# Two-layer encoder: window attention, pooling, dense feed-forward and expert feed-forward

A Trainium2 kernel in raw Bass, and a series of changes to it. Each change is traced through the code, then its result is given.

Each layer normalises the tokens, transposes them, runs a mixing stage of window attention and pooled means, and then a feed-forward stage, which is dense in layer 0 and routed to experts in layer 1. The sync queue streams weight blocks through a ring of three slots. The Scalar engine copies each half block to a high part, the Vector engine subtracts to get the low part, and the Tensor engine adds three products of the parts in PSUM. In mixing, eight groups pass through `scores`, `add_bias`, `exps`, `normalise`, `turn`, `probs_out` and `values` on the Tensor, Vector and Scalar engines, with the remaining projection fills interleaved, while Pool builds bias tables and part of the window means. Beyond the program order of each queue, the order between instructions, on one engine or across engines, comes from counting semaphores such as `half_done`, `fill_dve` and `prob_ready`.

## The inputs

The reference program's inputs, by name, type and shape:

~~~text
x: float32 [1, 256, 1024]
mix_norm_pre: float32 [2, 1024]
mix_norm_post: float32 [2, 1024]
ffn_norm_pre: float32 [2, 1024]
ffn_norm_post: float32 [2, 1024]
w_in: float32 [2, 1024, 2048]
pool_w: float32 [2, 4, 128, 128]
pool_scale: float32 [2, 512]
na_rpb: float32 [2, 16, 15, 31]
w_out: float32 [2, 1024, 1024]
dense_w_gate: float32 [1, 1024, 4096]
dense_w_up: float32 [1, 1024, 4096]
dense_w_down: float32 [1, 4096, 1024]
moe_router: float32 [1, 1024, 8]
moe_w_gate: float32 [1, 8, 1024, 3584]
moe_w_up: float32 [1, 8, 1024, 3584]
moe_w_down: float32 [1, 8, 3584, 1024]
~~~

## The kernel

This version passes the check below. Parts that the changes do not touch are left out, as marked.

~~~python
from contextlib import ExitStack
import concourse.bass as bass
from concourse import mybir
from concourse.alu_op_type import AluOpType as ALU
ACT = mybir.ActivationFunctionType
AX = mybir.AxisListType
F32 = mybir.dt.float32
F32R = mybir.dt.float32r
I32 = mybir.dt.int32
P = 128
D = 1024
DT = D // P
S = 256
NT = S // P
DEPTH = 2
C4 = 512
C2 = 256
HEADS = 16
HD = 32
ROWS, COLS = 4, 64
QC = 32
WIN = 40
WIN0 = 24
KWIN = 16
RPB_H, RPB_R = 15 * 31, 31
RW = 3 * RPB_H + 3 * RPB_R + (WIN - 1) + 8 + 1
MASKED = -1e30
EPS = 1e-6
POOL_PAD = 8
FE = 3584
DBLOCKS = 4096 // C4
EBLOCKS = FE // C4
NE = 8
CAP = 80
EXTRA = 2 * S // (CAP + 1)
ITEMS = NE + EXTRA
GROUPS = 8
RING = 3
STAGE = 3
MIX_LOADS = 6
DENSE_LOADS = 3 * DBLOCKS
PER_ITEM = 3 * EBLOCKS
MOE0 = 2 * MIX_LOADS + DENSE_LOADS
assert PER_ITEM % RING == 0 and 2 * PER_ITEM % STAGE == 0 and 2 * MOE0 % STAGE == 0
def ffn_order(blocks):
    order = [("gate", 0), ("up", 0)]
    for b in range(1, blocks):
        order += [("gate", b), ("down", b - 1), ("up", b)]
    return order + [("down", blocks - 1)]
DENSE = ffn_order(DBLOCKS)
EXPERT = ffn_order(EBLOCKS)
EXPERT[-3:] = [EXPERT[-2], EXPERT[-3], EXPERT[-1]]
K_ID, K_TRI, K_ONE = 0, P, 2 * P
K_IOTA = 3 * P
K_MASK = K_IOTA + CAP
K_EDGE = K_MASK + 2 * WIN
K_LT = K_EDGE + 64
K_EPS = K_LT + 64
K_ALL = K_EPS + 1
def mixing_first_load(layer):
    return layer * (MIX_LOADS + DENSE_LOADS)
def hybrid_encoder(nc, x, mix_pre, mix_post, ffn_pre, ffn_post, w_in, pool_w, pool_scale, rpb,
                   w_out, d_gate, d_up, d_down, router, e_gate, e_up, e_down, consts, out):
    with ExitStack() as ctx:
        def sem(name):
            return ctx.enter_context(nc.semaphore(name))
        plan_top = [-(-nc.sbuf_base // 32) * 32]
        def sb(name, shape, dt=F32, over=None, skip=0):
            size = 4
            for n in shape[1:]:
# ... lines 71 to 148 left out
        def query_order(ap):
            v = ap.rearrange("p (r b c) -> p r b c", b=2, r=ROWS)
            a = [list(d) for d in v.ap]
            return bass.AP(v.tensor, v.offset + QC - 1, a[:-1] + [[-1, QC]])
        def token_order(ap):
            v = ap.rearrange("p (n c) -> p n c", c=QC)
            a = [list(d) for d in v.ap]
            return bass.AP(v.tensor, v.offset + QC - 1, a[:-1] + [[-1, QC]])
        def pt(k):
            t = pt01 if k < 2 else pt23
            return t[:, k % 2, :].rearrange("p (k m q) -> p k m q", k=2, m=4)
        def columns_half(ap, c):
            return ap.rearrange("p (t n) -> p t n", t=DT)[:, :, c * C2:(c + 1) * C2]
        def halves(seq, rows_first):
            out_ = []
            for c in range(2):
                n = 2 * seq + c
                src = ring[:, seq % RING, :]
                hi, lo = w_hi[:, n % STAGE, :], w_lo[:, n % STAGE, :]
                if rows_first:
                    out_.append((src[:, c * 8 * C2:(c + 1) * 8 * C2], hi, lo))
                else:
                    out_.append((columns_half(src, c), hi.rearrange("p (t n) -> p t n", t=DT),
                                 lo.rearrange("p (t n) -> p t n", t=DT)))
            return out_
        def rows_first(seq):
            j = seq % (MIX_LOADS + DENSE_LOADS)
            return 4 <= j < MIX_LOADS or (j >= MIX_LOADS and DENSE[j - MIX_LOADS][0] == "down")
        pa, pb, pc, pd = (ctx.enter_context(nc.psum_tensor(n, [P, 2 * C4], F32)) for n in ("pa", "pb", "pc", "pd"))
        w_landed = [sem(f"w_landed{i}") for i in range(RING)]
        hi_ready = sem("hi_ready")
        split_ready = sem("split_ready")
        half_done = sem("half_done")
        cst_landed = sem("cst_landed")
        x_landed = sem("x_landed")
        rows_landed = sem("rows_landed")
        poolw_landed = sem("poolw_landed")
        gpre_landed = sem("gpre_landed")
        gpost_landed = sem("gpost_landed")
        router_landed = sem("router_landed")
        rwords_landed = [[sem(f"rwords_landed{layer}_{i}") for i in range(2)] for layer in range(DEPTH)]
        bias_part = sem("bias_part")
        cols_tp = sem("cols_tp")
        cols_ready = sem("cols_ready")
        squares = sem("squares")
        rms_pre = sem("rms_pre")
        hs_ready = sem("hs_ready")
        hs_tp = sem("hs_tp")
        hT_hi_ready = sem("hT_hi_ready")
        hT_ready = sem("hT_ready")
        fill_act = sem("fill_act")
        fill_dve = sem("fill_dve")
        qk_done = sem("qk_done")
        scored = sem("scored")
# ... lines 203 to 210 left out
        pool_step = sem("pool_step")
        delta_ready = sem("delta_ready")
        delta_dve_ready = sem("delta_dve_ready")
        pmix_done = sem("pmix_done")
# ... lines 215 to 257 left out
        def load_rwords(eng, layer, quarter):
            n = 4 * layer + quarter
            first = layer * HEADS * RPB_H + 4 * quarter * RPB_H + 7 * RPB_R + RPB_R // 2 - 8
            if n >= 2:
                eng.wait_ge(bias_part, 2 * (n - 1))
            for r in range(ROWS):
                src = bass.AP(rpb.tensor, first - RPB_R * r - (QC - 1), [[1, QC], [1, RW]])
                eng.dma_start(rwords[n % 2][QC * r:QC * (r + 1), :], src).then_inc(
                    rwords_landed[layer][quarter % 2], 16)
        def window_delta(eng, link, layer, g, bufs):
            w = 2 << g
            src, n = uT[:, g, :], S + 2 * POOL_PAD
            for k in range(g + 1):
                n -= 1 << k
                dst = bufs[k % 2]
                link(eng.tensor_tensor(dst[:, 0:n], src[:, 0:n], src[:, (1 << k):(1 << k) + n], ALU.add))
                src = dst
            at = POOL_PAD - w // 2
            mean = src[:, at:at + S]
            link(eng.tensor_scalar(mean, mean, 1.0 / w, None, ALU.mult))
            ends = bass.AP(src, mean.offset, [list(mean.ap[0]), [S - 8, 2], [1, 8]])
            link(eng.tensor_tensor(ends, ends, edge[:, g], ALU.mult))
            return eng.tensor_tensor(delta[:, g, :], mean, uT[:, g, POOL_PAD:POOL_PAD + S], ALU.subtract)
        MH = 2 * MOE0
        PH = 2 * PER_ITEM
        block = ctx.enter_context(nc.Block())
        @block.sync
        def _(sp):
            sp.dma_start(h[:, :, :], x[0].rearrange("(t p) n -> p t n", p=P)).then_inc(x_landed, 16)
            sp.dma_start(cst[:, :], consts).then_inc(cst_landed, 16)
            def load(seq, src, tiles):
                if seq >= RING:
                    sp.wait_ge(split_ready, 2 * (seq - RING) + 2)
                dst = ring[:, seq % RING, :].rearrange("p (t n) -> p t n", t=tiles)
                sp.dma_start(dst, src).then_inc(w_landed[seq % RING], 16)
            def by_tile(w):
                return w.rearrange("(t p) n -> p t n", p=P)
            for layer in range(DEPTH):
                s0 = mixing_first_load(layer)
                wi, wo = by_tile(w_in[layer]), by_tile(w_out[layer])
                for j, c in enumerate((1, 2, 3, 0)):
                    load(s0 + j, wi[:, :, c * C4:(c + 1) * C4], DT)
                    if layer == 0:
                        load_rwords(sp, 0, j)
                load(s0 + 4, wo[:, 4:8, :], 4)
                load(s0 + 5, wo[:, 0:4, :], 4)
                if layer == 0:
# ... lines 305 to 311 left out
            def load_item(i, expert):
                views = {n: w[0, bass.ds(expert, 1)].rearrange("e (t p) n -> p (e t) n", p=P)
                         for n, w in (("gate", e_gate), ("up", e_up), ("down", e_down))}
                for j, (what, b) in enumerate(EXPERT):
                    src = views[what]
                    src = src[:, 4 * b:4 * b + 4, :] if what == "down" else src[:, :, b * C4:(b + 1) * C4]
                    n = 4 if what == "down" else DT
                    sp.wait_ge(split_ready, i * PH + MH + 2 * (j - RING) + 2)
                    sp.dma_start(ring[:, (MOE0 + j) % RING, :].rearrange("p (t n) -> p t n", t=n), src).then_inc(
                        w_landed[(MOE0 + j) % RING], 16)
            with sp.Fori(0, NE) as e:
                load_item(e, e)
            sp.wait_ge(plan_ready, 1)
            extra = sp.value_load(plan[0:1, 7:8], min_val=0, max_val=EXTRA)
            with sp.Fori(0, EXTRA) as n:
                with sp.If(n < extra):
                    expert = sp.value_load(plan[0:1, bass.ds(n, 1)], min_val=0, max_val=NE - 1)
                    load_item(n + NE, expert)
            for t in range(NT):
                sp.wait_ge(h_ready, 2 * 3 + t + 1)
                sp.dma_start(out[0, t * P:(t + 1) * P, :], h[:, t, :]).then_inc(out_landed, 16)
            sp.wait_ge(out_landed, 16 * NT)
        @block.gpsimd
        def _(pool):
            steps = [0]
            def link(ins):
                steps[0] += 1
                ins.then_inc(pool_step, 1)
                pool.wait_ge(pool_step, steps[0])
            def load_gpre(n):
                src = (mix_pre if n % 2 == 0 else ffn_pre)[n // 2]
                if n:
                    pool.wait_ge(hs_ready, 2 * n)
                pool.dma_start(gpre[:, :], src.partition_broadcast(P)).then_inc(gpre_landed, 16)
            def load_gpost(n):
                src = (mix_post if n % 2 == 0 else ffn_post)[n // 2]
                if n:
                    pool.wait_ge(h_ready, 2 * n)
                pool.dma_start(gpost[:, :], src.partition_broadcast(P)).then_inc(gpost_landed, 16)
# ... lines 351 to 353 left out
                    pool.wait_ge(rwords_landed[layer][quarter % 2], 64 * (quarter // 2 + 1))
                    for b in range(2):
                        at = rwords[n % 2][:, 8 - 8 * b:]
                        words = bass.AP(at.tensor, at.offset,
                                        [list(at.ap[0]), [RPB_H, 4], [RPB_R, ROWS], [1, WIN]])
                        m = mask[:, b, :].unsqueeze(1).unsqueeze(1).broadcast_to([P, 4, ROWS, WIN])
                        pool.tensor_tensor(biasv[:, 4 * quarter:4 * quarter + 4, b], words, m, ALU.add).then_inc(
                            bias_part, 1)
                    if layer and quarter < 2:
                        load_rwords(pool, layer, quarter + 2)
            def window_means(layer):
                pool.wait_ge(fill_act, 4 * layer + 4)
                for g in range(2):
                    window_delta(pool, link, layer, g, (win_a, win_b)).then_inc(delta_ready, 1)
                    pool.wait_ge(delta_ready, 2 * layer + g + 1)
            def plan_items():
                def f(c, n):
                    return rt[:, c:c + n]
                def te(ap):
                    return ap.rearrange("p (t e) -> p t e", t=NT)
                gates, pos, cnt = f(80, 16), f(96, 16), f(112, 8)
                extras, base, inc, tmp8 = f(120, 8), f(128, 8), f(136, 8), f(216, 8)
                rho, slots, item, tmp = f(144, 16), f(160, 16), f(176, 16), f(192, 16)
                row = f(208, 8)
                big = f(256, 64).rearrange("p (e f) -> p e f", e=NE)
                def sum_last(dst, src, n):
                    while n > 2:
                        n //= 2
                        lo, hi = (src[..., 0:n], src[..., n:2 * n])
                        link(pool.tensor_tensor(lo, lo, hi, ALU.add))
                    link(pool.tensor_tensor(dst, src[..., 0:1], src[..., 1:2], ALU.add))
                pool.wait_ge(slots_ready, 1)
                link(pool.tensor_scalar(extras, cnt, CAP + 0.5, None, ALU.is_gt))
                link(pool.tensor_scalar(rho, pos, CAP - 0.5, None, ALU.is_gt))
                k = 2
                while k * CAP < S:
                    link(pool.tensor_scalar(tmp8, cnt, k * CAP + 0.5, None, ALU.is_gt))
                    link(pool.tensor_tensor(extras, extras, tmp8, ALU.add))
                    link(pool.tensor_scalar(tmp, pos, k * CAP - 0.5, None, ALU.is_gt))
                    link(pool.tensor_tensor(rho, rho, tmp, ALU.add))
                    k += 1
                link(pool.tensor_tensor(big, before, extras.unsqueeze(1).broadcast_to([P, NE, NE]), ALU.mult))
                sum_last(base.unsqueeze(2), big, NE)
                link(pool.tensor_tensor(inc, base, extras, ALU.add))
                link(pool.tensor_scalar(slots, rho, -float(CAP), 1.0, ALU.mult, ALU.add))
                link(pool.tensor_tensor(slots, slots, pos, ALU.add))
                link(pool.tensor_tensor(te(item), te(rho), base.unsqueeze(1).broadcast_to([P, NT, NE]), ALU.add))
                link(pool.tensor_scalar(tmp, rho, 0.5, None, ALU.is_gt))
                link(pool.tensor_tensor(item, item, tmp, ALU.mult))
                own = f(256, 16)
                for n in range(EXTRA):
                    for src, dst in ((slots, item_pos), (gates, item_gate)):
                        link(pool.tensor_scalar(own, item, float(n + 1), None, ALU.is_equal))
                        link(pool.tensor_tensor(own, own, src, ALU.mult))
                        sum_last(dst[:, :, NE + n:NE + n + 1], te(own), NE)
                    link(pool.tensor_scalar(tmp8, inc, n + 0.5, None, ALU.is_lt))
                    sum_last(row[:, n:n + 1], tmp8, NE)
                link(pool.tensor_scalar(item_pos[:, :, NE:ITEMS], item_pos[:, :, NE:ITEMS], -1.0, None, ALU.add))
                if EXTRA < 7:
                    link(pool.memset(row[:, EXTRA:7], 0.0))
                link(pool.tensor_scalar(row[:, 0:7], row[:, 0:7], float(NE - 1), None, ALU.min))
                link(pool.tensor_copy(row[:, 7:8], inc[:, 7:8]))
                for a, pad in ((item_pos, -1.0), (item_gate, 0.0)):
                    link(pool.memset(a[:, :, ITEMS], pad))
                pool.tensor_copy(plan[0:1, :], row[0:1, :]).then_inc(plan_ready, 1)
            load_gpre(0)
            pool.dma_start(rows[:, :], pool_scale.rearrange("l (t p) -> (l t) p", p=P)).then_inc(rows_landed, 16)
            link(pool.memset(uT[:, :, :], 0.0))
            for layer in range(DEPTH):
# ... lines 423 to 449 left out
        def _(pe):
            mm = pe.matmul
            def product(dst, still, moving, start, stop):
                mm(dst, still[0], moving[0], start=start, stop=False)
                mm(dst, still[0], moving[1], start=False, stop=False)
                return mm(dst, still[1], moving[0], start=False, stop=stop)
            def split_half(n, item=None):
                pe.wait_ge(split_ready, n + 1 if item is None else item * PH + n + 1)
                return w_hi[:, n % STAGE, :], w_lo[:, n % STAGE, :]
            def transposes(n):
                for t in range(NT):
                    pe.wait_ge(hs_ready, 2 * n + t + 1)
                    bank = (pc, pd)[t]
                    for dt in range(DT):
                        ins = pe.transpose(bank[:, dt * P:(dt + 1) * P], hs[:, t, dt * P:(dt + 1) * P], ident)
                        if dt % 4 == 3:
                            ins.then_inc(hs_tp, 1)
                pe.wait_ge(hT_ready, 4 * (n + 1))
            def mixing(layer):
                h0 = 2 * mixing_first_load(layer)
                def fill(f, part):
                    if part == 0 and f >= 2:
                        pe.wait_ge((fill_act, fill_dve)[f % 2], 4 * layer + f // 2)
                    parts = [w.rearrange("p (t n) -> p t n", t=DT) for w in split_half(h0 + f)]
                    dst = pc[:, (f % 2) * C4 + part * C2:(f % 2) * C4 + (part + 1) * C2]
                    for dt in range(DT):
                        tok = (hT_hi[:, dt, :], hT_lo[:, dt, :])
                        if f in (4, 5):
                            still = [a[:, part * P:(part + 1) * P] for a in tok]
                            moving = [w[:, dt, :] for w in parts]
                        else:
                            still = [w[:, dt, part * P:(part + 1) * P] for w in parts]
                            moving = tok
                        ins = product(dst, still, moving, dt == 0, dt == DT - 1)
                    if part == 1:
                        ins.then_inc(half_done, 1)
                def scores(g):
                    b, rho = g // 4, g % 4
                    if g == 0:
                        pe.wait_ge(fill_act, 4 * layer + 2)
                        pe.wait_ge(fill_dve, 4 * layer + 2)
                    else:
                        pe.wait_ge(scored, GROUPS * layer + g)
                    rows32 = slice(HD * rho, HD * (rho + 1))
                    for m in range(4):
                        q = qT[rows32, m, b * P:(b + 1) * P]
                        k = kT[rows32, m, :].rearrange("p (r c) -> p r c", r=ROWS)[:, :, WIN0 * b:WIN0 * b + WIN]
                        ins = mm(pa[:, m * 256:m * 256 + ROWS * WIN], q, k, start=True, stop=True)
                    ins.then_inc(qk_done, 1)
                def turn(g):
                    pe.wait_ge(prob_ready, GROUPS * layer + g + 1)
                    if g or layer:
                        pe.wait_ge(pt_dve, GROUPS * layer + g)
                        pe.wait_ge(pt_act, GROUPS * layer + g)
                    for kt in range(2):
                        for m in range(4):
                            ins = pe.transpose(pb[:, kt * C4 + m * P:kt * C4 + (m + 1) * P],
                                               prob[:, g % 2, m, 2 * kt:2 * kt + 2, :].rearrange("p i j -> p (i j)"),
                                               ident)
                        ins.then_inc((tp0_done, tp1_done)[kt], 1)
                def values(g):
                    b, rho = g // 4, g % 4
                    pe.wait_ge(pt_dve, GROUPS * layer + g + 1)
                    pe.wait_ge(pt_act, GROUPS * layer + g + 1)
                    if g == 0:
                        pe.wait_ge(fill_act, 4 * layer + 3)
                        pe.wait_ge(fill_dve, 4 * layer + 3)
                    for m in range(4):
                        c = (4 * m + rho) * HD
                        for kt in range(2):
                            ins = mm(pd[HD * rho:HD * (rho + 1), b * C4 + m * P:b * C4 + (m + 1) * P],
                                     vv[:, kt, c:c + HD], pt(g % 4)[:, kt, m, :], start=kt == 0, stop=kt == 1)
                    ins.then_inc(pv_done, 1)
                def project(half, src):
                    parts = [w.rearrange("p (t n) -> p t n", t=2) for w in split_half(h0 + 8 + half)]
                    def products(et, t):
                        e = 2 * (half % 2) + et
                        still = [a[:, e, t * P:(t + 1) * P] for a in src]
                        for j in range(2):
                            ins = product((pa, pb)[t][:, j * C4:(j + 1) * C4], still,
                                          [w[:, et, j * C4:(j + 1) * C4] for w in parts],
                                          half == 0 and et == 0, half == 3 and et == 1)
                        return ins
                    if half < 3:
                        for et in range(2):
                            for t in range(NT):
                                ins = products(et, t)
                    else:
                        products(0, 0)
                        products(1, 0).then_inc(tile0_done, 1)
                        products(0, 1)
                        ins = products(1, 1)
                    ins.then_inc(half_done, 1)
                for f in range(4):
                    fill(f, 0)
                    fill(f, 1)
                if layer == 0:
                    pe.wait_ge(rows_landed, 16)
                    pe.transpose(pb[:, 0:8], rows[:, :], ident[0:8, 0:8]).then_inc(cols_tp, 1)
                    pe.wait_ge(cols_ready, 1)
                for g in range(GROUPS):
                    scores(g)
                    fill(4 + g // 2, g % 2)
                    if g:
                        turn(g - 1)
                    if g == 4:
                        values(0)
                        values(1)
                    elif g == 5:
                        values(2)
                        values(3)
                    elif g > 5:
                        values(g - 2)
                turn(7)
                values(6)
                values(7)
                pe.wait_ge(yaT_ready, 2 * (layer + 1))
                project(0, (yaT_hi, yaT_lo))
                pe.wait_ge(poolw_landed, 16 * (layer + 1))
                pe.wait_ge(fill_act, 4 * layer + 4)
                pe.wait_ge(fill_dve, 4 * layer + 4)
                pe.wait_ge(delta_ready, 2 * (layer + 1))
                pe.wait_ge(delta_dve_ready, 2 * (layer + 1))
                for g in range(4):
                    ins = mm(pc[:, g * S:(g + 1) * S], poolw[:, g, :], delta[:, g, :], start=True, stop=True)
                ins.then_inc(pmix_done, 1)
                project(1, (yaT_hi, yaT_lo))
                pe.wait_ge(ypT_ready, layer + 1)
                project(2, (ypT_hi, ypT_lo))
                project(3, (ypT_hi, ypT_lo))
            def dense():
                h0 = 2 * MIX_LOADS
                for j, (what, b) in enumerate(DENSE):
                    for c in range(2):
                        parts = split_half(h0 + 2 * j + c)
                        if what == "down":
                            parts = [w.rearrange("p (t n) -> p t n", t=2) for w in parts]
                            pe.wait_ge(dhid_ready, 2 * b + c + 1)
                            for t in range(NT):
                                for f in range(2):
                                    still = [a[:, 2 * c + f, t * P:(t + 1) * P] for a in (dhid_hi, dhid_lo)]
                                    for n in range(2):
                                        ins = product((pa, pb)[t][:, n * C4:(n + 1) * C4], still,
                                                      [w[:, f, n * C4:(n + 1) * C4] for w in parts],
                                                      b == 0 and c == 0 and f == 0,
# ... lines 595 to 597 left out
                        else:
# ... lines 599 to 602 left out
                            for f in range(2):
                                for dt in range(DT):
                                    ins = product(bank[:, f * S:(f + 1) * S], [w[:, dt, f * P:(f + 1) * P] for w in parts],
                                                  (hT_hi[:, dt, :], hT_lo[:, dt, :]), dt == 0, dt == DT - 1)
                        ins.then_inc(half_done, 1)
            def routing():
# ... lines 609 to 624 left out
                mm(pb[:, C4 + 2 * NE:C4 + 3 * NE], ones, sel[:, 0], start=True, stop=False)
                mm(pb[:, C4 + 2 * NE:C4 + 3 * NE], ones, sel[:, 1], start=False, stop=True).then_inc(count_done, 1)
            def gather(i):
                pe.wait_ge(pick_ready, i + 1)
# ... lines 629 to 649 left out
            def expert_pass(i):
# ... lines 651 to 659 left out
                for j, (what, b) in enumerate(EXPERT):
# ... lines 661 to 690 left out
                    if (what, b) == ("up", 0):
                        for t in range(NT):
                            ins = pe.transpose(pb[0:CAP, C4 + t * P:C4 + (t + 1) * P], gpick[:, t, :], ident)
                        ins.then_inc(spread_tp, 1)
                    if (what, b) == ("down", 2):
# ... lines 696 to 712 left out
            with pe.Fori(0, EXTRA) as n:
                with pe.If(n < extra):
                    expert_pass(n + NE)
            for t in range(NT):
                combine(extra + NE, t)
        @block.scalar
        def _(act):
            counts = {"split": 0, "squares": 0}
            def split_to(n):
                while counts["split"] < n:
                    k = counts["split"]
                    seq, c = k // 2, k % 2
                    if c == 0:
                        act.wait_ge(w_landed[seq % RING], 16 * (seq // RING + 1))
                    if k >= STAGE:
                        act.wait_ge(half_done, k - STAGE + 1)
                    src, hi, _ = halves(seq, rows_first(seq))[c]
                    act.activation(hi, src, ACT.Copy).then_inc(hi_ready, 1)
                    counts["split"] += 1
            def rms(dst, src, c):
                counts["squares"] += 1
                s = st[:, c:c + 1]
                act.activation(dst, src, ACT.Square, accum_out=s).then_inc(squares, 1)
                act.wait_ge(squares, counts["squares"])
                return act.activation(s, s, ACT.Sqrt, scale=1.0 / D, bias=cst[:, K_EPS:K_EPS + 1])
# ... lines 738 to 750 left out
            def post_norm(n, value):
                act.preload_act_table(ACT.Sqrt)
                for t in range(NT):
                    if n == 3:
                        act.wait_ge(facc_done, value + 2 * t + 2)
                    elif t == 0:
                        act.wait_ge(tile0_done, n + 1)
                    else:
                        act.wait_ge(half_done, value)
                    src = facc[:, t, :] if n == 3 else (pa, pb)[t][:, :]
                    rms(hs[:, t, :], src, 8 + 2 * n + t).then_inc(rms_post, 1)
            def mixing(layer):
                h0 = 2 * mixing_first_load(layer)
                def fill_q():
                    act.wait_ge(half_done, h0 + 1)
                    for m in range(2):
                        dst = qT[:, m, :].rearrange("p (b r c) -> p r b c", b=2, r=ROWS)
                        ins = act.activation(dst, query_order(pc[:, m * S:(m + 1) * S]), ACT.Copy, scale=HD ** -0.5)
                    ins.then_inc(fill_act, 1)
                def fill(f, dst):
                    act.wait_ge(half_done, h0 + f + 1)
                    act.activation(dst, pc[:, 0:C4].rearrange("p (a n) -> p a n", a=2), ACT.Copy).then_inc(fill_act, 1)
                def exps(g):
                    b = g // 4
                    act.wait_ge(negmax_ready, GROUPS * layer + g + 1)
                    for m in range(4):
                        p = prob[:, g % 2, m, :, WIN0 * b:WIN0 * b + WIN]
                        ins = act.activation(p, p, ACT.Exp, bias=negmax[:, g % 2, m:m + 1],
                                             accum_out=sums[:, g % 2, m:m + 1])
                    ins.then_inc(exp_done, 1)
                def probs_out(g):
                    act.wait_ge(tp1_done, GROUPS * layer + g + 1)
                    if g >= 4:
                        act.wait_ge(pv_done, GROUPS * layer + g - 3)
                    act.activation(pt(g % 4)[:, 1], pb[:, C4:2 * C4].rearrange("p (m q) -> p m q", m=4),
                                   ACT.Copy).then_inc(pt_act, 1)
                act.preload_act_table(ACT.Exp)
                split_to(h0 + 3)
                fill_q()
                split_to(h0 + 5)
                fill(2, kT[:, 0:2, :])
                split_to(h0 + 6)
                for g in range(GROUPS):
                    exps(g)
                    if g:
                        probs_out(g - 1)
                    if g == 1:
                        fill(4, vv[:, :, 0:C2])
                    if g == 5:
                        fill(6, uT[:, 0:2, POOL_PAD:POOL_PAD + S])
                    if g % 2:
                        split_to(h0 + 7 + g // 2)
                probs_out(7)
                for b in range(2):
                    if b:
                        split_to(h0 + 11)
                    act.wait_ge(pv_done, GROUPS * layer + 4 * (b + 1))
                    dst = yaT_hi[:, :, :].rearrange("p e (r c) -> p (e r) c", r=ROWS)[:, :, QC * b:QC * (b + 1)]
                    act.activation(dst, token_order(pd[:, b * C4:(b + 1) * C4]), ACT.Copy).then_inc(yaT_hi_ready, 1)
                if layer:
                    act.wait_ge(router_landed, 16)
                    act.activation(router_hi[:, :, :], router_sb[:, :, :], ACT.Copy).then_inc(router_hi_ready, 1)
                else:
                    act.wait_ge(cols_ready, 1)
                act.wait_ge(pmix_done, layer + 1)
                for g in range(4):
                    c = 4 * layer + g
                    ins = act.activation(ypT_hi[:, g, :], pc[:, g * S:(g + 1) * S], ACT.Copy, scale=cols[:, c:c + 1])
                ins.then_inc(ypT_hi_ready, 1)
                split_to(h0 + 14 if layer == 0 else h0 + 12)
            def dense():
                h0 = 2 * MIX_LOADS
# ... lines 823 to 837 left out
            def expert_split(i, k):
                seq, c = MOE0 + k // 2, k % 2
                if c == 0:
                    act.wait_ge(w_landed[seq % RING], i * (16 * PER_ITEM // RING) + 16 * (seq // RING + 1))
                act.wait_ge(half_done, i * PH + MH + k - STAGE + 1)
                src, hi, _ = halves(seq, EXPERT[k // 2][0] == "down")[c]
# ... lines 844 to 850 left out
            def tokens_gathered(i):
                act.wait_ge(gather_done, i + 1)
                act.activation(xnat[0:CAP, C4:2 * C4], pa[0:CAP, C4:2 * C4], ACT.Copy).then_inc(xnat_act, 1)
            def expert_pass(i, first, last):
# ... lines 855 to 862 left out
                def hidden_turned(b):
                    act.wait_ge(eT_tp, i * EBLOCKS + b + 1)
                    act.activation(eT_hi[:, b % 2].rearrange("p f n -> p (f n)"), pb[:, 0:4 * CAP],
                                   ACT.Copy).then_inc(eT_hi_ready, 1)
                for j, (what, b) in enumerate(EXPERT):
                    for c in range(2):
# ... lines 869 to 879 left out
                        if (what, b, c) == ("up", 0, 1):
                            act.wait_ge(spread_tp, i + 1)
                            act.activation(spread[0:CAP, :], pb[0:CAP, C4:C4 + S], ACT.Copy).then_inc(spread_ready, 1)
                        if (what, b, c) == ("down", 2, 1):
                            tokens_gathered(i + 1)
# ... lines 885 to 920 left out
        def _(dve):
            counts = {"step": 0, "split": 0}
            def link(ins):
                counts["step"] += 1
                ins.then_inc(dve_step, 1)
                dve.wait_ge(dve_step, counts["step"])
            def split_to(n):
                while counts["split"] < n:
                    k = counts["split"]
                    dve.wait_ge(hi_ready, k + 1)
                    src, hi, lo = halves(k // 2, rows_first(k // 2))[k % 2]
                    dve.tensor_tensor(lo, src, hi.bitcast(F32), ALU.subtract).then_inc(split_ready, 1)
                    counts["split"] += 1
            def rms_inverse(c):
                link(dve.reciprocal(st[:, c:c + 1], st[:, c:c + 1]))
            def pre_norm(n):
# ... lines 937 to 942 left out
                for t in range(NT):
                    for k in range(2):
                        dve.wait_ge(hT_hi_ready, 4 * n + 2 * t + k + 1)
                        part = (slice(None), slice(4 * k, 4 * k + 4), slice(t * P, (t + 1) * P))
                        dve.tensor_tensor(hT_lo[part],
                                          (pc, pd)[t][:, k * C4:(k + 1) * C4].rearrange("p (a n) -> p a n", a=4),
                                          hT_hi[part].bitcast(F32), ALU.subtract).then_inc(hT_ready, 1)
            def post_norm(n):
                dve.wait_ge(gpost_landed, 16 * (n + 1))
# ... lines 952 to 958 left out
            def mixing(layer):
                h0 = 2 * mixing_first_load(layer)
                def fill_q():
                    dve.wait_ge(half_done, h0 + 2)
                    for m in range(2, 4):
                        dst = qT[:, m, :].rearrange("p (b r c) -> p r b c", b=2, r=ROWS)
                        ins = dve.tensor_scalar(dst, query_order(pc[:, m * S:(m + 1) * S]), HD ** -0.5, None, ALU.mult)
                    ins.then_inc(fill_dve, 1)
                def fill(f, dst):
                    dve.wait_ge(half_done, h0 + f + 1)
                    dve.tensor_copy(dst, pc[:, C4:2 * C4].rearrange("p (a n) -> p a n", a=2)).then_inc(fill_dve, 1)
                def add_bias(g):
                    b, rho = g // 4, g % 4
                    if g == 0:
                        dve.wait_ge(bias_part, 8 * (layer + 1))
                    if g >= 2:
                        dve.wait_ge(tp1_done, GROUPS * layer + g - 1)
                    if g % 4 < 2:
                        c = WIN if b == 0 else 0
                        dve.memset(prob[:, g % 2, :, :, c:c + COLS - WIN].rearrange("p m i j -> p (m i) j"), 0.0)
                    dve.wait_ge(qk_done, GROUPS * layer + g + 1)
                    win = prob[:, g % 2, :, :, WIN0 * b:WIN0 * b + WIN]
                    sc = pa[:, :].rearrange("p (m n) -> p m n", m=4)[:, :, 0:ROWS * WIN].rearrange(
                        "p m (i j) -> p m i j", i=ROWS)
                    bs = bias[:, :].rearrange("p (m r b i j) -> p m r b i j", m=4, r=4, b=2, i=ROWS)[:, :, rho, b]
                    dve.tensor_tensor(win, sc, bs, ALU.add).then_inc(scored, 1)
                    dve.wait_ge(scored, GROUPS * layer + g + 1)
                    nm = negmax[:, g % 2, :]
                    link(dve.tensor_reduce(nm, win, AX.XY, ALU.max))
                    dve.tensor_scalar(nm, nm, -1.0, None, ALU.mult).then_inc(negmax_ready, 1)
                def normalise(g):
                    win = prob[:, g % 2, :, :, WIN0 * (g // 4):WIN0 * (g // 4) + WIN]
                    r = rinv[:, g % 2, :]
                    dve.wait_ge(exp_done, GROUPS * layer + g + 1)
                    link(dve.reciprocal(r, sums[:, g % 2, :]))
                    for m in range(4):
                        ins = dve.tensor_scalar(win[:, m], win[:, m], r[:, m:m + 1], None, ALU.mult)
                    ins.then_inc(prob_ready, 1)
                def probs_out(g):
                    dve.wait_ge(tp0_done, GROUPS * layer + g + 1)
                    if g >= 4:
                        dve.wait_ge(pv_done, GROUPS * layer + g - 3)
                    dve.tensor_copy(pt(g % 4)[:, 0], pb[:, 0:C4].rearrange("p (m q) -> p m q", m=4)).then_inc(
                        pt_dve, 1)
                split_to(h0 + 4)
                fill_q()
                split_to(h0 + 6)
                fill(3, kT[:, 2:4, :])
                if layer == 0:
                    dve.wait_ge(cols_tp, 1)
                    dve.tensor_copy(cols[:, :], pb[:, 0:8]).then_inc(cols_ready, 1)
                for g in range(GROUPS):
                    if g:
                        normalise(g - 1)
                    add_bias(g)
                    if g:
                        probs_out(g - 1)
                    if g == 3:
                        fill(5, vv[:, :, C2:C4])
                    if g == 7:
                        fill(7, uT[:, 2:4, POOL_PAD:POOL_PAD + S])
                    if g % 2:
                        split_to(h0 + 7 + g // 2)
                normalise(7)
                probs_out(7)
                for b in range(2):
                    if b:
                        window_delta(dve, link, layer, 3, (win_c, win_d)).then_inc(delta_dve_ready, 1)
                        dve.wait_ge(delta_dve_ready, 2 * layer + 1)
                        window_delta(dve, link, layer, 2, (win_c, win_d)).then_inc(delta_dve_ready, 1)
                    dve.wait_ge(yaT_hi_ready, 2 * layer + b + 1)
                    cut = [a[:, :, :].rearrange("p e (r c) -> p (e r) c", r=ROWS)[:, :, QC * b:QC * (b + 1)]
                           for a in (yaT_lo, yaT_hi)]
                    dve.tensor_tensor(cut[0], token_order(pd[:, b * C4:(b + 1) * C4]), cut[1].bitcast(F32),
                                      ALU.subtract).then_inc(yaT_ready, 1)
                split_to(h0 + 11)
                if layer:
                    dve.wait_ge(router_hi_ready, 1)
                    dve.tensor_tensor(router_lo[:, :, :], router_sb[:, :, :], router_hi[:, :, :].bitcast(F32),
                                      ALU.subtract).then_inc(router_ready, 1)
                dve.wait_ge(ypT_hi_ready, layer + 1)
                for g in range(4):
# ... lines 1041 to 1044 left out
                ins.then_inc(ypT_ready, 1)
                split_to(h0 + 14 if layer == 0 else h0 + 12)
            def dense():
                h0 = 2 * MIX_LOADS
                for j, (what, b) in enumerate(DENSE):
                    for c in range(2):
                        k = h0 + 2 * j + c
                        split_to(k + 3)
                        if what == "up":
                            dve.wait_ge(half_done, k + 1)
# ... lines 1055 to 1061 left out
            def routing():
                def f(c, n):
                    return rt[:, c:c + n]
                def te(ap):
                    return ap.rearrange("p (t e) -> p t e", t=NT)
# ... lines 1067 to 1072 left out
                dve.wait_ge(logits_done, 1)
                dve.tensor_copy(lgT[:, :], pb[0:NE, 0:S]).then_inc(lgT_ready, 1)
                dve.wait_ge(logits_tp, 1)
                link(dve.tensor_copy(lg, pa[:, 0:16]))
# ... lines 1077 to 1105 left out
            def expert_split(i, k):
                seq, c = MOE0 + k // 2, k % 2
                dve.wait_ge(hi_ready, i * PH + MH + k + 1)
                src, hi, lo = halves(seq, EXPERT[k // 2][0] == "down")[c]
                dve.tensor_tensor(lo, src, hi.bitcast(F32), ALU.subtract).then_inc(split_ready, 1)
# ... lines 1111 to 1120 left out
            def tokens_gathered(i):
                dve.wait_ge(gather_done, i + 1)
                dve.tensor_copy(xnat[0:CAP, 0:C4], pa[0:CAP, 0:C4]).then_inc(xnat_dve, 1)
# ... lines 1124 to 1144 left out
                def hidden_turned(b):
                    dve.wait_ge(eT_hi_ready, i * EBLOCKS + b + 1)
                    dve.tensor_tensor(eT_lo[:, b % 2].rearrange("p f n -> p (f n)"), pb[:, 0:4 * CAP],
                                      eT_hi[:, b % 2].rearrange("p f n -> p (f n)").bitcast(F32),
                                      ALU.subtract).then_inc(eT_ready, 1)
# ... lines 1150 to 1203 left out
_INS = ['x', 'mix_norm_pre', 'mix_norm_post', 'ffn_norm_pre', 'ffn_norm_post', 'w_in', 'pool_w', 'pool_scale',
# ... lines 1205 to 1228 left out
def kernel(**inputs):
# ... lines 1230 to 1234 left out
    for name in _INS:
        a = np.ascontiguousarray(inputs[name])
        arrays[f"in_{name}"] = a
        args.append(nc.dram_tensor(f"in_{name}", a.shape, mybir.dt.from_np(a.dtype), kind="ExternalInput").ap())
    consts = shape_constants()
    arrays["in_consts"] = consts
    args.append(nc.dram_tensor("in_consts", consts.shape, F32, kind="ExternalInput").ap())
    args.append(nc.dram_tensor("out", (1, S, D), F32, kind="ExternalOutput").ap())
# ... lines 1243 to 1246 left out
~~~

## The check

Each version is built for the chip and then run in the instruction-level simulator with its race detector on. The run must end, and the outputs must be finite and agree with the reference within bounds. A version can fail by a data race (a PSUM bank conflict among them), a semaphore race, a deadlock, NaN or inf, wrong values, a read of memory that it has not written, or a refusal by the build. The simulator fills memory that was never written with NaN and refuses most reads of bytes that still belong to an earlier tile.

## Change 1, to the kernel above

~~~diff
--- before.py
+++ after.py
@@ -473,6 +473,8 @@
                     parts = [w.rearrange("p (t n) -> p t n", t=DT) for w in split_half(h0 + f)]
                     dst = pc[:, (f % 2) * C4 + part * C2:(f % 2) * C4 + (part + 1) * C2]
                     for dt in range(DT):
+                        if (f, part, dt) == (0, 0, 4):
+                            pe.wait_ge(hT_ready, 4 * (2 * layer + 1))
                         tok = (hT_hi[:, dt, :], hT_lo[:, dt, :])
                         if f in (4, 5):
                             still = [a[:, part * P:(part + 1) * P] for a in tok]
@@ -540,18 +542,18 @@
                         products(0, 1)
                         ins = products(1, 1)
                     ins.then_inc(half_done, 1)
+                if layer == 0:
+                    pe.wait_ge(rows_landed, 16)
+                    pe.transpose(pb[:, 0:8], rows[:, :], ident[0:8, 0:8]).then_inc(cols_tp, 1)
                 for f in range(4):
                     fill(f, 0)
                     fill(f, 1)
-                if layer == 0:
-                    pe.wait_ge(rows_landed, 16)
-                    pe.transpose(pb[:, 0:8], rows[:, :], ident[0:8, 0:8]).then_inc(cols_tp, 1)
-                    pe.wait_ge(cols_ready, 1)
+                pe.wait_ge(cols_ready, 1)
                 for g in range(GROUPS):
                     scores(g)
-                    fill(4 + g // 2, g % 2)
                     if g:
                         turn(g - 1)
+                    fill(4 + g // 2, g % 2)
                     if g == 4:
                         values(0)
                         values(1)
~~~

The change adds a `hT_ready` wait inside the first `fill`, moves the `rows` transpose into `pb` ahead of the four fills, makes the `cols_ready` wait unconditional, and puts `turn(g - 1)` before `fill`. Two things are to be checked: whether `pb[:, 0:8]` stays intact until the Vector engine has copied it to `cols`, and whether every wait in the reordered group loop can be met.

In layer 0 `pe.transpose(pb[:, 0:8], rows[:, :], ident[0:8, 0:8])` now precedes the four fills. The fills write only `pc` and `scores` writes only `pa`. The next write of `pb` is `turn(0)` in trip 1, behind `pe.wait_ge(cols_ready, 1)`, which the Vector engine's copy of `pb[:, 0:8]` raises. Fills 0 to 3 need nothing from that copy, so the Vector engine reaches it after `fill(3, ...)`. In layer 1 the count of 1 already stands. The added `hT_ready` wait asks for 4 and 12, which `transposes` also asks for with n = 2 * layer.

In trip g, `turn(g - 1)` waits for `prob_ready` from `normalise(g - 1)` and for `pt_dve` and `pt_act` from `probs_out(g - 2)`. Behind these stand `add_bias(g - 1)`, `exps(g - 1)` and `turn(g - 2)`, fed by Tensor-engine trips up to g - 1. The `half_done` counts above h0 + 4 met on the way, h0 + 5, h0 + 6 and h0 + 7, come from trips 1, 3 and 5, finished by then. No wait ahead of `turn(g - 1)` needs trip g's own `fill`, so the loop advances.

Verdict: it passes the check.

Result: the version passed the check.

## Change 2, to the kernel above

~~~diff
--- before.py
+++ after.py
@@ -175,6 +175,7 @@
             j = seq % (MIX_LOADS + DENSE_LOADS)
             return 4 <= j < MIX_LOADS or (j >= MIX_LOADS and DENSE[j - MIX_LOADS][0] == "down")
         pa, pb, pc, pd = (ctx.enter_context(nc.psum_tensor(n, [P, 2 * C4], F32)) for n in ("pa", "pb", "pc", "pd"))
+        half_landed = sem("half_landed")
         w_landed = [sem(f"w_landed{i}") for i in range(RING)]
         hi_ready = sem("hi_ready")
         split_ready = sem("split_ready")
@@ -289,6 +290,9 @@
                 if seq >= RING:
                     sp.wait_ge(split_ready, 2 * (seq - RING) + 2)
                 dst = ring[:, seq % RING, :].rearrange("p (t n) -> p t n", t=tiles)
+                if seq == 0:
+                    sp.dma_start(dst[:, :, 0:C2], src[:, :, 0:C2]).then_inc(half_landed, 16)
+                    dst, src = dst[:, :, C2:C4], src[:, :, C2:C4]
                 sp.dma_start(dst, src).then_inc(w_landed[seq % RING], 16)
             def by_tile(w):
                 return w.rearrange("(t p) n -> p t n", p=P)
@@ -363,9 +367,11 @@
                         load_rwords(pool, layer, quarter + 2)
             def window_means(layer):
                 pool.wait_ge(fill_act, 4 * layer + 4)
-                for g in range(2):
+                for g in range(3):
+                    if g == 2:
+                        pool.wait_ge(fill_dve, 4 * layer + 4)
                     window_delta(pool, link, layer, g, (win_a, win_b)).then_inc(delta_ready, 1)
-                    pool.wait_ge(delta_ready, 2 * layer + g + 1)
+                    pool.wait_ge(delta_ready, 3 * layer + g + 1)
             def plan_items():
                 def f(c, n):
                     return rt[:, c:c + n]
@@ -549,9 +555,9 @@
                     pe.wait_ge(cols_ready, 1)
                 for g in range(GROUPS):
                     scores(g)
-                    fill(4 + g // 2, g % 2)
                     if g:
                         turn(g - 1)
+                    fill(4 + g // 2, g % 2)
                     if g == 4:
                         values(0)
                         values(1)
@@ -568,8 +574,8 @@
                 pe.wait_ge(poolw_landed, 16 * (layer + 1))
                 pe.wait_ge(fill_act, 4 * layer + 4)
                 pe.wait_ge(fill_dve, 4 * layer + 4)
-                pe.wait_ge(delta_ready, 2 * (layer + 1))
-                pe.wait_ge(delta_dve_ready, 2 * (layer + 1))
+                pe.wait_ge(delta_ready, 3 * (layer + 1))
+                pe.wait_ge(delta_dve_ready, layer + 1)
                 for g in range(4):
                     ins = mm(pc[:, g * S:(g + 1) * S], poolw[:, g, :], delta[:, g, :], start=True, stop=True)
                 ins.then_inc(pmix_done, 1)
@@ -722,7 +728,9 @@
                 while counts["split"] < n:
                     k = counts["split"]
                     seq, c = k // 2, k % 2
-                    if c == 0:
+                    if k == 0:
+                        act.wait_ge(half_landed, 16)
+                    elif c == 0 or k == 1:
                         act.wait_ge(w_landed[seq % RING], 16 * (seq // RING + 1))
                     if k >= STAGE:
                         act.wait_ge(half_done, k - STAGE + 1)
@@ -1008,24 +1016,20 @@
                     dve.wait_ge(cols_tp, 1)
                     dve.tensor_copy(cols[:, :], pb[:, 0:8]).then_inc(cols_ready, 1)
                 for g in range(GROUPS):
-                    if g:
-                        normalise(g - 1)
                     add_bias(g)
                     if g:
                         probs_out(g - 1)
+                    normalise(g)
                     if g == 3:
                         fill(5, vv[:, :, C2:C4])
                     if g == 7:
                         fill(7, uT[:, 2:4, POOL_PAD:POOL_PAD + S])
                     if g % 2:
                         split_to(h0 + 7 + g // 2)
-                normalise(7)
                 probs_out(7)
                 for b in range(2):
                     if b:
                         window_delta(dve, link, layer, 3, (win_c, win_d)).then_inc(delta_dve_ready, 1)
-                        dve.wait_ge(delta_dve_ready, 2 * layer + 1)
-                        window_delta(dve, link, layer, 2, (win_c, win_d)).then_inc(delta_dve_ready, 1)
                     dve.wait_ge(yaT_hi_ready, 2 * layer + b + 1)
                     cut = [a[:, :, :].rearrange("p e (r c) -> p (e r) c", r=ROWS)[:, :, QC * b:QC * (b + 1)]
                            for a in (yaT_lo, yaT_hi)]
~~~

The change splits the first weight load in two, moves the group 2 window from the Vector engine to the Pool engine, and reorders `turn`, `fill` and `normalise`. Two things are to be checked: whether the two transfers into ring slot 0 are each awaited before `split_to` reads them, and whether `fill(7, ...)` is complete in `uT` before the Vector engine's `window_delta` reads it.

`load` sends columns 0 to 255 of slot 0's eight tiles on `half_landed` and columns 256 to 511 on `w_landed[0]`, 16 each. In the Scalar engine's `split_to`, k = 0 reads the first columns after `half_landed` 16 and k = 1 the others after `w_landed[0]` 16. Seq 3 brings that count to 32, its own threshold. Both transfers are awaited.

`fill(7, ...)` writes `uT[:, 2:4]` in trip 7, now behind `normalise(7)`, and counts on `fill_dve`, which Pool and the Tensor engine await but the Vector engine does not. Before `window_delta(dve, link, layer, 3, (win_c, win_d))` the Vector engine waits for `hi_ready`, `tp0_done`, `pv_done` and `yaT_hi_ready`. The furthest-reaching, `tp0_done` at 8 * layer + 8, rests on `turn(7)` and so on `prob_ready` from `normalise(7)`, the last instruction before the copy.

The read of `uT[:, 3]` therefore races with the copy. On a chip three Vector instructions stand between them, and the Trainium skill's VectorE page found one enough in the cases it measured; the check asks for a wait all the same.

Verdict: it fails with a data race.

Result: the version failed with a data race.

~~~text
RaceCondition: Single-core race (core 0)
READ(uT_66) without proper synchronization with prior op WRITE(uT_66) which is DVE instruction #98, but this READ is only synchronized with DVE instructions through #97.
Prior Instruction I-8175 : DVE TensorCopy wait:S[half_done]>=8 out=[dt.float32@uT_66_set+552:[[1088, 128], [272, 2], [1, 256]]] in=[dt.float32@pc_set+512:[[1024, 128], [1, 512]]]  update:S[fill_dve]++1
Current Instruction I-8183 : DVE TensorTensor out=[dt.float32@win_c_88_set:[[272, 128], [1, 271]]] in=[dt.float32@uT_66_set+816:[[1088, 128], [1, 271]], dt.float32@uT_66_set+817:[[1088, 128], [1, 271]]] op=AluOpType.add  update:S[dve_step]++1
~~~

## Change 3, to the kernel above

~~~diff
--- before.py
+++ after.py
@@ -175,6 +175,7 @@
             j = seq % (MIX_LOADS + DENSE_LOADS)
             return 4 <= j < MIX_LOADS or (j >= MIX_LOADS and DENSE[j - MIX_LOADS][0] == "down")
         pa, pb, pc, pd = (ctx.enter_context(nc.psum_tensor(n, [P, 2 * C4], F32)) for n in ("pa", "pb", "pc", "pd"))
+        half_landed = sem("half_landed")
         w_landed = [sem(f"w_landed{i}") for i in range(RING)]
         hi_ready = sem("hi_ready")
         split_ready = sem("split_ready")
@@ -289,6 +290,9 @@
                 if seq >= RING:
                     sp.wait_ge(split_ready, 2 * (seq - RING) + 2)
                 dst = ring[:, seq % RING, :].rearrange("p (t n) -> p t n", t=tiles)
+                if seq == 0:
+                    sp.dma_start(dst[:, :, 0:C2], src[:, :, 0:C2]).then_inc(half_landed, 16)
+                    dst, src = dst[:, :, C2:C4], src[:, :, C2:C4]
                 sp.dma_start(dst, src).then_inc(w_landed[seq % RING], 16)
             def by_tile(w):
                 return w.rearrange("(t p) n -> p t n", p=P)
~~~

The change loads the first weight block as two column halves, the first counted on the new semaphore `half_landed` and the second on `w_landed[0]`. Two things are to be checked: whether `w_landed[0]` still rises by 16 for each load of its ring slot, and whether the Scalar engine's `split_to` reads each half of slot 0 only after that half has landed.

`if seq == 0:` is true once, since layer 1 starts at `mixing_first_load(1)` = 30. The first transfer adds 16 to `half_landed`. The line `sp.dma_start(dst, src).then_inc(w_landed[seq % RING], 16)` still runs once per load, with `dst` and `src` narrowed to columns 256 to 511. Slot 0 thus counts 16 for seq 0 and 32 for seq 3, as `16 * (seq // RING + 1)` asks.

`split_to` waits only for `w_landed[0]` at 16 before it reads columns 0 to 255, which the first transfer brought. Both transfers are issued from SP, one behind the other, and both patterns have 128 as their outermost dimension, so each is spread over the same 16 DMA engines. The Trainium skill's page "DMA: Bandwidth & Descriptors" states that each engine consumes descriptors in ring order and that its semaphore increment lands only after every earlier write from that engine.

Each of the second transfer's 16 increments therefore follows that engine's share of the first. The full count of 16 covers both halves, for k = 0 and for k = 1.

Verdict: it passes the check.

Result: the version passed the check.

## Change 4, on top of change 3

~~~diff
--- before.py
+++ after.py
@@ -553,9 +553,9 @@
                     pe.wait_ge(cols_ready, 1)
                 for g in range(GROUPS):
                     scores(g)
-                    fill(4 + g // 2, g % 2)
                     if g:
                         turn(g - 1)
+                    fill(4 + g // 2, g % 2)
                     if g == 4:
                         values(0)
                         values(1)
@@ -572,8 +572,8 @@
                 pe.wait_ge(poolw_landed, 16 * (layer + 1))
                 pe.wait_ge(fill_act, 4 * layer + 4)
                 pe.wait_ge(fill_dve, 4 * layer + 4)
-                pe.wait_ge(delta_ready, 2 * (layer + 1))
-                pe.wait_ge(delta_dve_ready, 2 * (layer + 1))
+                pe.wait_ge(delta_ready, 3 * (layer + 1))
+                pe.wait_ge(delta_dve_ready, layer + 1)
                 for g in range(4):
                     ins = mm(pc[:, g * S:(g + 1) * S], poolw[:, g, :], delta[:, g, :], start=True, stop=True)
                 ins.then_inc(pmix_done, 1)
@@ -726,7 +726,9 @@
                 while counts["split"] < n:
                     k = counts["split"]
                     seq, c = k // 2, k % 2
-                    if c == 0:
+                    if k == 0:
+                        act.wait_ge(half_landed, 16)
+                    elif c == 0 or k == 1:
                         act.wait_ge(w_landed[seq % RING], 16 * (seq // RING + 1))
                     if k >= STAGE:
                         act.wait_ge(half_done, k - STAGE + 1)
@@ -788,8 +790,8 @@
                         act.wait_ge(pv_done, GROUPS * layer + g - 3)
                     act.activation(pt(g % 4)[:, 1], pb[:, C4:2 * C4].rearrange("p (m q) -> p m q", m=4),
                                    ACT.Copy).then_inc(pt_act, 1)
+                split_to(h0 + 3)
                 act.preload_act_table(ACT.Exp)
-                split_to(h0 + 3)
                 fill_q()
                 split_to(h0 + 5)
                 fill(2, kT[:, 0:2, :])
@@ -1012,11 +1014,10 @@
                     dve.wait_ge(cols_tp, 1)
                     dve.tensor_copy(cols[:, :], pb[:, 0:8]).then_inc(cols_ready, 1)
                 for g in range(GROUPS):
-                    if g:
-                        normalise(g - 1)
                     add_bias(g)
                     if g:
                         probs_out(g - 1)
+                    normalise(g)
                     if g == 3:
                         fill(5, vv[:, :, C2:C4])
                     if g == 7:
~~~

The change makes the Scalar engine wait on `half_landed`, moves the Exp table preload, puts `turn` before `fill`, calls `normalise(g)` inside each iteration, and alters two thresholds before the pooling matmuls. Two things are to be checked: whether each group's `prob` is normalised exactly once, and whether `delta_ready` and `delta_dve_ready` are raised as often as the Tensor engine's new thresholds require.

The loop calls `normalise(g)` in trips 0 to 7, and the line `normalise(7)` behind the loop still stands, so group 7 is scaled twice. Its first call ends in four `tensor_scalar` instructions that read `rinv[:, 1, m]`; only the last counts, on `prob_ready`. The Vector engine then waits for `half_done` at h0 + 8, which rests on `turn(6)` and so on `prob_ready` 7, for `hi_ready`, and for `exp_done` 8, already reached. None rests on `prob_ready` 8.

The second call's `dve.reciprocal` thus overwrites `rinv[:, 1, :]` without a wait on those reads, which is a race. The stored value would be equal, but the scaling behind it shrinks `prob[:, 1]` again.

`window_means` raises `delta_ready` twice per layer, while layer 0 now asks for 3. Pool's layer 1 needs `fill_act` 8, from fills behind that very wait, a circle. `delta_dve_ready` rises twice where 1 is asked. The Tensor engine gets there only after `yaT_ready` 2, raised behind the second `normalise(7)`, so the race on `rinv` is met first.

Verdict: it fails with a data race.

Result: the version failed with a data race.

~~~text
RaceCondition: Single-core race (core 0)
WRITE(rinv_77) without proper synchronization with prior op READ(rinv_77) which is DVE instruction #94, but this WRITE is only synchronized with DVE instructions through #93.
Prior Instruction I-8144 : DVE TensorScalarPtr wait:S[dve_step]>=18 out=[dt.float32@prob_70_set+1048:[[2048, 128], [64, 4], [1, 40]]] in=[dt.float32@prob_70_set+1048:[[2048, 128], [64, 4], [1, 40]], dt.float32@rinv_77_set+4:[[8, 128], [1, 1]]] op0=AluOpType.mult reverse0=False op1=AluOpType.bypass reverse1=False apply_transpose=False is_tensor_scalar_addr=False is_scalar_tensor_tensor=False is_tensor_tensor_scan=False negate_second_output=False 
Current Instruction I-8153 : DVE Reciprocal wait:S[exp_done]>=8 out=[dt.float32@rinv_77_set+4:[[8, 128], [1, 4]]] in=[dt.float32@sums_76_set+4:[[8, 128], [1, 4]]]  update:S[dve_step]++1
~~~

## Change 5, on top of change 3

~~~diff
--- before.py
+++ after.py
@@ -367,9 +367,11 @@
                         load_rwords(pool, layer, quarter + 2)
             def window_means(layer):
                 pool.wait_ge(fill_act, 4 * layer + 4)
-                for g in range(2):
+                for g in range(3):
+                    if g == 2:
+                        pool.wait_ge(fill_dve, 4 * layer + 4)
                     window_delta(pool, link, layer, g, (win_a, win_b)).then_inc(delta_ready, 1)
-                    pool.wait_ge(delta_ready, 2 * layer + g + 1)
+                    pool.wait_ge(delta_ready, 3 * layer + g + 1)
             def plan_items():
                 def f(c, n):
                     return rt[:, c:c + n]
@@ -553,9 +555,9 @@
                     pe.wait_ge(cols_ready, 1)
                 for g in range(GROUPS):
                     scores(g)
-                    fill(4 + g // 2, g % 2)
                     if g:
                         turn(g - 1)
+                    fill(4 + g // 2, g % 2)
                     if g == 4:
                         values(0)
                         values(1)
@@ -572,8 +574,8 @@
                 pe.wait_ge(poolw_landed, 16 * (layer + 1))
                 pe.wait_ge(fill_act, 4 * layer + 4)
                 pe.wait_ge(fill_dve, 4 * layer + 4)
-                pe.wait_ge(delta_ready, 2 * (layer + 1))
-                pe.wait_ge(delta_dve_ready, 2 * (layer + 1))
+                pe.wait_ge(delta_ready, 3 * (layer + 1))
+                pe.wait_ge(delta_dve_ready, layer + 1)
                 for g in range(4):
                     ins = mm(pc[:, g * S:(g + 1) * S], poolw[:, g, :], delta[:, g, :], start=True, stop=True)
                 ins.then_inc(pmix_done, 1)
@@ -726,7 +728,9 @@
                 while counts["split"] < n:
                     k = counts["split"]
                     seq, c = k // 2, k % 2
-                    if c == 0:
+                    if k == 0:
+                        act.wait_ge(half_landed, 16)
+                    elif c == 0 or k == 1:
                         act.wait_ge(w_landed[seq % RING], 16 * (seq // RING + 1))
                     if k >= STAGE:
                         act.wait_ge(half_done, k - STAGE + 1)
@@ -788,8 +792,8 @@
                         act.wait_ge(pv_done, GROUPS * layer + g - 3)
                     act.activation(pt(g % 4)[:, 1], pb[:, C4:2 * C4].rearrange("p (m q) -> p m q", m=4),
                                    ACT.Copy).then_inc(pt_act, 1)
+                split_to(h0 + 3)
                 act.preload_act_table(ACT.Exp)
-                split_to(h0 + 3)
                 fill_q()
                 split_to(h0 + 5)
                 fill(2, kT[:, 0:2, :])
@@ -1012,24 +1016,21 @@
                     dve.wait_ge(cols_tp, 1)
                     dve.tensor_copy(cols[:, :], pb[:, 0:8]).then_inc(cols_ready, 1)
                 for g in range(GROUPS):
-                    if g:
-                        normalise(g - 1)
                     add_bias(g)
                     if g:
                         probs_out(g - 1)
+                    normalise(g)
                     if g == 3:
                         fill(5, vv[:, :, C2:C4])
                     if g == 7:
                         fill(7, uT[:, 2:4, POOL_PAD:POOL_PAD + S])
                     if g % 2:
                         split_to(h0 + 7 + g // 2)
-                normalise(7)
                 probs_out(7)
                 for b in range(2):
                     if b:
+                        dve.wait_ge(fill_dve, 4 * layer + 4)
                         window_delta(dve, link, layer, 3, (win_c, win_d)).then_inc(delta_dve_ready, 1)
-                        dve.wait_ge(delta_dve_ready, 2 * layer + 1)
-                        window_delta(dve, link, layer, 2, (win_c, win_d)).then_inc(delta_dve_ready, 1)
                     dve.wait_ge(yaT_hi_ready, 2 * layer + b + 1)
                     cut = [a[:, :, :].rearrange("p e (r c) -> p (e r) c", r=ROWS)[:, :, QC * b:QC * (b + 1)]
                            for a in (yaT_lo, yaT_hi)]
~~~

The change adds the `half_landed` wait, moves the group 2 window to the Pool engine with new thresholds, and reorders `turn`, `fill`, `normalise` and the Exp preload. Two things are to be checked: whether both engines' `window_delta` calls read `uT` only after `fill(7, ...)` has completed, and whether the reordered `turn`, `normalise` and `probs_out` calls leave no circular wait.

`fill(7, ...)` writes `uT[:, 2:4]` and is the Vector engine's fourth `fill_dve` of a layer, after `fill_q`, `fill(3, ...)` and `fill(5, ...)`. Pool awaits `fill_act` at 4 * layer + 4 for groups 0 and 1, then `fill_dve` at 4 * layer + 4 for group 2. The Vector engine awaits the same `fill_dve` count before group 3. Pool raises `delta_ready` three times per layer and the Vector engine `delta_dve_ready` once, exactly the Tensor engine's thresholds.

In trip g, `scores(g)` needs `add_bias(g - 1)`, and `turn(g - 1)` needs `normalise(g - 1)` and both `probs_out(g - 2)`, all of trip g - 1. `add_bias(g)` needs `scores(g)` and `turn(g - 2)`, `probs_out(g - 1)` needs `turn(g - 1)`, `exps(g)` needs `add_bias(g)`, and `normalise(g)` needs `exps(g)`. Every need points to an earlier trip or an earlier call.

The `half_done` counts h0 + 5 to h0 + 8 come from trips 1, 3, 5 and 7, each behind a `turn` already satisfied. The `pv_done` counts that `probs_out` asks for come from trips 4 and 5. `normalise(7)` stands once, so `prob_ready` reaches 8 * layer + 8 for `turn(7)`, and no circle forms.

Verdict: it passes the check.

Result: the version passed the check.
